# A change to a kernel

A Trainium2 kernel in raw Bass. Each change is traced through the code before it is run; then its result is given, and at the end why.

## The inputs

From the reference program:

~~~python
D_MODEL = 1024
BATCH = 1
SEQ = 2048
DEPTH = 1
MEM_LEN = 256
SB_HEADS = 4
SB_HEAD_DIM = 128
SB_WIDTH = SB_HEADS * SB_HEAD_DIM
Q_BLOCK = 128
POOL_WINDOWS = (2, 4, 8, 16)
POOL_GROUPS = 4
POOL_GROUP_DIM = 128
POOL_WIDTH = POOL_GROUPS * POOL_GROUP_DIM
LRU_BLOCKS = 8
LRU_BLOCK_DIM = 64
LRU_WIDTH = LRU_BLOCKS * LRU_BLOCK_DIM
CONV_WIDTH = 4
LRU_C = 8.0
XA_HEADS = 4
XA_HEAD_DIM = 128
XA_WIDTH = XA_HEADS * XA_HEAD_DIM
N_BRANCH = 4
BRANCH_WIDTH = 512
DN_ALPHA = (2 * DEPTH) ** 0.25
DN_BETA = (8 * DEPTH) ** -0.25
LN_EPS = 1e-5
SPLIT_SIZES = (SB_WIDTH, SB_WIDTH, SB_WIDTH, SB_WIDTH, POOL_WIDTH, POOL_WIDTH, LRU_WIDTH, LRU_WIDTH, XA_WIDTH, XA_WIDTH, N_BRANCH * D_MODEL)
IN_WIDTH = 10 * 512 + N_BRANCH * D_MODEL
kernel_name = 'hybrid_stickbreak_pool_rglru_memxattn'
_drawn_inputs = setup_inputs
def setup_inputs(seed: int = 0) -> dict:
    key = jax.random.key(seed)
    ks = jax.random.split(key, 20)
    f32 = jnp.float32
    nrm = lambda k, shape, fan_in, mult=1.0: jax.random.normal(k, shape, f32) * (fan_in ** -0.5) * mult
    x = jax.random.normal(ks[0], (BATCH, SEQ, D_MODEL), f32)
    mem = jax.random.normal(ks[1], (BATCH, MEM_LEN, D_MODEL), f32)
    w_in = nrm(ks[2], (DEPTH, D_MODEL, IN_WIDTH), D_MODEL)
    w_pool = nrm(ks[3], (DEPTH, POOL_GROUPS, POOL_GROUP_DIM, POOL_GROUP_DIM), POOL_GROUP_DIM)
    pool_scale = 1.0 + 0.02 * jax.random.normal(ks[4], (DEPTH, POOL_WIDTH), f32)
    conv_w = nrm(ks[5], (DEPTH, CONV_WIDTH, LRU_WIDTH), CONV_WIDTH)
    conv_b = 0.01 * jax.random.normal(ks[6], (DEPTH, LRU_WIDTH), f32)
    w_rg = nrm(ks[7], (DEPTH, LRU_BLOCKS, LRU_BLOCK_DIM, LRU_BLOCK_DIM), LRU_BLOCK_DIM)
    b_rg = 0.01 * jax.random.normal(ks[8], (DEPTH, LRU_WIDTH), f32)
    w_ig = nrm(ks[9], (DEPTH, LRU_BLOCKS, LRU_BLOCK_DIM, LRU_BLOCK_DIM), LRU_BLOCK_DIM)
    b_ig = 0.01 * jax.random.normal(ks[10], (DEPTH, LRU_WIDTH), f32)
    a_c = jax.random.uniform(ks[11], (DEPTH, LRU_WIDTH), f32, minval=0.9, maxval=0.999)
    sig = a_c ** (1.0 / LRU_C)
    lru_L = jnp.log(sig) - jnp.log1p(-sig)
    w_mem_kv = nrm(ks[12], (DEPTH, D_MODEL, 2 * XA_WIDTH), D_MODEL)
    w_branch = nrm(ks[13], (DEPTH, N_BRANCH, BRANCH_WIDTH, D_MODEL), BRANCH_WIDTH, DN_BETA)
    w_out = nrm(ks[14], (DEPTH, D_MODEL, D_MODEL), D_MODEL, DN_BETA)
    ln_g = 1.0 + 0.02 * jax.random.normal(ks[15], (DEPTH, D_MODEL), f32)
    ln_b = 0.02 * jax.random.normal(ks[16], (DEPTH, D_MODEL), f32)
    return {'x': x, 'mem': mem, 'w_in': w_in, 'w_pool': w_pool, 'pool_scale': pool_scale,
            'conv_w': conv_w, 'conv_b': conv_b, 'w_rg': w_rg, 'b_rg': b_rg, 'w_ig': w_ig, 'b_ig': b_ig,
            'lru_L': lru_L, 'w_mem_kv': w_mem_kv, 'w_branch': w_branch, 'w_out': w_out,
            'ln_g': ln_g, 'ln_b': ln_b}
def setup_inputs(seed=0):
    import zlib
    import numpy as np
    out = dict(_drawn_inputs(seed))
    spreads = {}
    factors = {'mem': 6.048,
     'pool_scale': 200.0,
     'conv_b': 200.0,
     'b_rg': 200.0,
     'b_ig': 200.0,
     'w_mem_kv': 5.701,
     'ln_g': 23.431,
     'ln_b': 23.421,
     'conv_w': 25.984,
     'w_rg': 64.0,
     'w_ig': 37.592,
     'lru_L': 44.536}
    for name, (base, spread) in spreads.items():
        noise = np.random.default_rng([zlib.crc32(name.encode()), seed]).standard_normal(out[name].shape)
        drawn = base * np.exp(spread * noise) if base else spread * noise
        out[name] = __import__('jax').numpy.asarray(drawn.astype(out[name].dtype))
    for name, factor in factors.items():
        out[name] = (out[name] * factor).astype(out[name].dtype)
    return out
~~~

## The kernel

This version passes the check below. Parts that the changes do not touch are left out, as marked.

~~~python
from contextlib import ExitStack
import concourse.bass as bass
from concourse import mybir
F32 = mybir.dt.float32
F32R = mybir.dt.float32r
ALU = mybir.AluOpType
ACT = mybir.ActivationFunctionType
AX_X = mybir.AxisListType.X
P = 128
SEQ = 2048
D = 1024
MEM = 256
HALVES = 2
T = SEQ // HALVES
C = 512
# ... lines 16 to 52 left out
BLOCKS = C // P
# ... lines 54 to 58 left out
def wait_if(engine, semaphore, count):
    if count > 0:
        engine.wait_ge(semaphore, count)
# ... lines 62 to 69 left out
STEPS = [steps_of(h) for h in range(HALVES)]
# ... lines 71 to 102 left out
def build(nc, xt, xrow, memt, w8, w4, wgate, wpool, prm, cst, ln_g, ln_b, out):
    with ExitStack() as ctx:
# ... lines 105 to 108 left out
        def sem(name):
            return ctx.enter_context(nc.semaphore(name))
# ... lines 111 to 117 left out
        R = 148
# ... lines 119 to 142 left out
        REST = at("REST", R + 32, [BLOCKS, C + 2])
        WTH = at("WTH", R + 40.03125, [2, BLOCKS, HALF], F32R)
        KC = [at(f"KC{i}", R + 48.03125 + 4 * i, [2, C], F32R) for i in range(2)]
        KEEP = at("KEEP", R + 56.03125, [2, C + 2])
# ... lines 147 to 151 left out
        PS = [at(f"PS{i}", R + 32 + 4.0625 * i, [HALO + T]) for i in range(2)]
        PLH = at("PLH", R + 40.125, [T], F32R)
        PLL = at("PLL", R + 44.125, [T], F32R)
        PU = at("PU", R + 48.25, [HALO + T])
        PG = [at(f"PG{i}", R + 52.3125 + 4 * i, [T]) for i in range(2)]
        WPR = at("WPR", R, [HEADS, P])
        WPH = at("WPH", R + 2, [HEADS, P], F32R)
        WPL = at("WPL", R + 28, [HEADS, P], F32R)
        LI_ = [at(f"LI{i}", R + k, [T]) for i, k in enumerate((0, 4, 44.03125))]
        LR_ = [at(f"LR{i}", R + k, [T]) for i, k in enumerate((28, 8, 52.0625))]
        LI, LR = [LI_[i] for i in (0, 1, 0, 2)], [LR_[i] for i in (0, 1, 0, 2)]
        XC = [at(f"XC{i}", R + 32 + 4 * i, [T]) for i in range(2)]
        LU_ = [at(f"LU{i}", R + k, [4 + T]) for i, k in enumerate((48.03125, 40))]
        LG = [at(f"LG{i}", R + 52.0625 + 4 * i, [T]) for i in range(2)]
        LA, LT = at("LA", R + 60.0625, [T]), at("LT", R + 64.0625, [T])
        WGR = at("WGR", R + 68.25, [2, P])
        XQH = at("XQH", R + 32, [T], F32R)
        PR = [at(f"PR{c}", R + 36 + 4 * c, [C // P, MEM]) for c in range(NC)]
        PTH = [at(f"PTH{c}", R + k, [MEM // P, C], F32R) for c, k in enumerate((44, 60.25))]
        PTL = [at(f"PTL{c}", R + k, [MEM // P, C], F32R) for c, k in enumerate((0, 64.25))]
        XQL = at("XQL", R + 48, [T], F32R)
        XQR = at("XQR", R + 48, [T])
        AG = [at(f"AG{i}", R + 52 + 4 * i, [T]) for i in range(2)]
        KM = [at(f"KM{i}", R + 68.25 + i, [MEM], F32R) for i in range(2)]
        VM = [at(f"VM{i}", R + k, [MEM // P, P], F32R) for i, k in enumerate((70.25, 28))]
        WO = [[at(f"WO{i}H", 32 * i, [KD, C], F32R), at(f"WO{i}L", 32 * i + 16, [KD, C], F32R)] for i in range(2)]
        MERGED = at("MERGED", 64, [FT, T])
        MH = [at(f"MH{i}", 96 + 4 * i, [KD, P], F32R) for i in range(2)]
        ML = [at(f"ML{i}", 104 + 4 * i, [KD, P], F32R) for i in range(2)]
        LNG = at("LNG", R + 28, [D])
        LNB = at("LNB", R + 16, [D])
        RES = [at(f"RES{i}", R + k, [D]) for i, k in enumerate((20, 64.25, 24))]
        OR = [at(f"OR{i}", k, [KD, P]) for i, k in enumerate((112, 116, 120, 134, 124, 138, 128, 142))]
        XBE = {b: at(f"XBE{b}", R + k, [2, C]) for b, k in ((T3, 0), (T3 + 1, 12), (T1, 4), (T1 + 1, 8))}
        XRAW = [at(f"XRAW{j}", R + 32 + 8 * j, [2, T]) for j in range(KD // 2)]
        CRAW = at("CRAW", 96, [C_ALL])
        MW = at("MW", 32, [MEM_TILES, KD, P])
        MRAW = at("MRAW", R + 8, [KD, MEM])
        KMA = [at(f"KMA{i}", R + 24 + 4 * i, [HEADS, MEM], F32R) for i in range(2)]
        VMA = [at(f"VMA{i}", R + k, [HEADS, MEM // P, P], F32R) for i, k in enumerate((16, 64.25))]
        pk_q = nc.dram_tensor("pk_q", (HALVES, HEADS, P, T), F32).ap()
        pk_k = nc.dram_tensor("pk_k", (HEADS, P, SEQ // C, 2, C), F32).ap()
        pk_v = nc.dram_tensor("pk_v", (HEADS, P, SEQ // P, 2, P), F32).ap()
        pk_y = nc.dram_tensor("pk_y", (2, P, T), F32).ap()
        pk_m = nc.dram_tensor("pk_m", (FT, P, T), F32).ap()
        km_keep = nc.dram_tensor("km_keep", (2, P, HEADS * MEM), F32).ap()
        vm_keep = nc.dram_tensor("vm_keep", (2, P, HEADS * MEM), F32).ap()
        def bank(name):
            return ctx.enter_context(nc.psum_tensor(name, [P, C], F32))
        J = [bank(f"J{i}") for i in range(3)]
        Z0, Z1, JX, ACC, OB = bank("Z0"), bank("Z1"), bank("JX"), bank("ACC"), bank("OB")
        ZB, TB_ = [Z0, Z1], [JX, ACC]
        BR = [[Z0, Z1], [ACC, OB]]
        KBANK = [ACC, OB, JX, J[2]]
        ROWS = J + [JX, Z0, Z1, ACC, OB]
        w_raw, w_hi, s_raw = [sem(f"w_raw{i}") for i in range(2)], sem("w_hi"), sem("s_raw")
        a_lo, s_lo, t_lo = sem("a_lo"), sem("s_lo"), sem("t_lo")
        pr_done, cp_done, ad_done = sem("pr_done"), sem("cp_done"), sem("ad_done")
        x_in, t_raw, x_hi, x_lo = [sem(f"x_in{i}") for i in range(KD // 2)], sem("t_raw"), sem("x_hi"), sem("x_lo")
        big_raw = [sem(f"big_raw{k}") for k in range(FT)]
        c_in, c_made, exp_l, small = sem("c_in"), sem("c_made"), sem("exp_l"), sem("small")
        m_in = [sem(f"m_in{i}") for i in range(2)]
        mk_hi, mk_kept = sem("mk_hi"), sem("mk_kept")
        mk_done, mk_free, mv_done, mv_free = sem("mk_done"), sem("mk_free"), sem("mv_done"), sem("mv_free")
        q_kept, k_kept, y_kept = sem("q_kept"), sem("k_kept"), sem("y_kept")
        v_kept = [sem("v_hi_kept"), sem("v_lo_kept")]
        k_hi, k_lo, q_in, q_hi, q_lo = sem("k_hi"), sem("k_lo"), sem("q_in"), sem("q_hi"), sem("q_lo")
# ... lines 219 to 225 stand in the diff
        b_raw, b_hi, b_lo = [sem(f"b_raw{i}") for i in range(2)], sem("b_hi"), sem("b_lo")
        branch_done, gate_sig, mu_done, merged = sem("branch_done"), sem("gate_sig"), sem("mu_done"), sem("merged")
        m_kept, mb_in, m_back = [sem(f"m_kept{i}") for i in range(2)], [sem(f"mb_in{i}") for i in range(2)], sem("m_back")
        pw_in, pw_hi, pw_lo = sem("pw_in"), sem("pw_hi"), sem("pw_lo")
        pl_f, pl_hi, pl_lo, mix_done = sem("pl_f"), sem("pl_hi"), sem("pl_lo"), sem("mix_done")
        gw_in, xc_act, xc_f = sem("gw_in"), sem("xc_act"), sem("xc_f")
        gates_done, l_sig, l_act = sem("gates_done"), sem("l_sig"), sem("l_act")
        l_var, l_root = sem("l_var"), sem("l_root")
        km_back, vm_back, xq_hi, xq_lo = sem("km_back"), sem("vm_back"), sem("xq_hi"), sem("xq_lo")
        sc_done, pt_hi, mx_done, ex_done = sem("sc_done"), sem("pt_hi"), sem("mx_done"), sem("ex_done")
        nm_done, tr_done, pt_done, xo_done = sem("nm_done"), sem("tr_done"), sem("pt_done"), sem("xo_done")
        wo_hi = sem("wo_hi")
        wo_dve, wo_pool = sem("wo_dve"), sem("wo_pool")
        mt_hi, mt_lod, mt_lop = sem("mt_hi"), sem("mt_lod"), sem("mt_lop")
        row_done, row_free, stat_done = sem("row_done"), sem("row_free"), sem("stat_done")
        xr_in, ln_in, var_done, std_done = [sem(f"xr_in{i}") for i in range(3)], sem("ln_in"), sem("var_done"), sem("std_done")
        inv_done, scaled, o_ready, o_rest = sem("inv_done"), sem("scaled"), sem("o_ready"), sem("o_rest")
        o_out = [sem(f"o_out{i}") for i in range(3)]
        LN = [SM2[:, 32 + 8 * i:40 + 8 * i] for i in range(2)]
        L_MEAN, L_VAR, L_STD, L_INV = 0, 1, 2, 3
        GLAST = HALVES * PAIRS - 1
        S_END = [first_step(half, HEADS) for half in range(HALVES)]
        G_END = [first_group(half, HEADS) for half in range(HALVES)]
        def y_count(half, n, h=KB):
            return half * NB * KB * NC + (n * KB + h) * NC
        def f_count(half, n, f=FT):
            return (half * NB + n) * FT + f
        def add_count(half, n, f=FT):
            return (half * (NB - 1) + n - 1) * FT + f
        def wait_kept(engine, half, n, f):
            engine.wait_ge(m_kept[f % 2], 16 * (half * 14 + n * 4 + f // 2 + 1))
        def quiet(g):
            return LRU0 <= g % PAIRS <= M2
        def raw_block(k, c):
            return XRAW[k // 2][:, :, c * C:(c + 1) * C]
        def sum_of(half, u):
            if half and u in (T2, T2 + 1):
                return raw_block(2 * (u - T2), 1)
            return XBE[u][:] if half and u in XBE else XBS[u][:]
        def unit(half, u):
            return raw_block(*PLAIN[u]) if u in PLAIN else sum_of(half, u), XBH[u][:], XBL[u][:]
        def row_number(t, part):
            return 2 * t + part if t < TB - 2 else 2 * (TB - 2) + 2 * part + t - (TB - 2)
        def places(half, of):
            return of[half], of[half + 1], of[(half + 2) % 3]
        def dest(g):
            kind, n, i = stage_of(g)
            if kind == "head":
                q, k, v = places(g // PAIRS, ST)
                return (v[:, ::-1], q[:]) if i % 2 else (q[:], k[:, ::-1])
            if kind == "merge":
                return GT[2 * i % 4][:], GT[(2 * i + 1) % 4][:]
            if kind == "pool":
                return PU[:, HALO:], PG[i % 2][:]
            if kind == "lru":
                return LU_[i % 2][:, 4:], LG[i % 2][:]
            return XQR[:], AG[i % 2][:]
        block = ctx.enter_context(nc.Block())
        @block.sync
        def _(sp):
            def load_w(g, p):
                if g > GLAST:
                    return
                wait_if(sp, s_raw, 4 * g)
                wait_if(sp, t_lo if p else a_lo, g)
                sp.dma_start(RAW[p][:], w8[MEM_TILES + 2 * (g % PAIRS) + p]).then_inc(w_raw[p], 16)
            def load_b(half, n, i):
# ... lines 293 to 318 left out
            def load_k(half, h, i):
# ... lines 320 to 322 left out
                wait_if(sp, z_done, BLOCKS * (n - 1))
# ... lines 324 to 410 left out
            def merge(half, n):
# ... lines 412 to 420 left out
                if n == 0:
                    sp.wait_ge(z_done, S_END[half])
# ... lines 423 to 549 left out
        def _(pe):
# ... lines 551 to 577 left out
                    wait_if(pe, ad_done, 4 * (g - 1) + 3)
                    wait_if(pe, cp_done, 4 * (g - 1) + 4)
                elif i == 4:
                    wait_if(pe, ad_done, 4 * (g - 1) + 4)
                    if g == 0:
                        pe.wait_ge(mk_free, HEADS)
                elif i == 6:
                    pe.wait_ge(cp_done, 4 * g + 1)
                elif i == 8:
                    pe.wait_ge(s_lo, 2 * g + 2)
                    pe.wait_ge(cp_done, 4 * g + 2)
                elif i == 10:
                    pe.wait_ge(cp_done, 4 * g + 3)
                elif i == 12:
                    pe.wait_ge(t_lo, g + 1)
                    pe.wait_ge(ad_done, 4 * g + 1)
                to, w, w0 = ((a, ONE, 0), (c, SUMMED, 0), (d, ONE, 4), (a, SUMMED, 4), (c, SUMMED, 8), (a, SUMMED, 12),
                             (d, TWO, 0))[i // 2]
                mm = block_product(to, w, w0 + i % 2 * 2, i, i in (0, 2, 4, 12), ks)
                if ks[-1] == 0:
                    return
                if i % 2:
                    mm.then_inc(pr_done, 1)
                if l < 2 * HEADS and l % 2 and i in (10, 12):
                    turn(g, 0 if i == 10 else 1)
            def turn(g, part):
                hh = g // PAIRS * HEADS + g % PAIRS // 2
                v, c = places(g // PAIRS, ST)[2], J[(g + 1) % 2]
                if part:
                    pe.wait_ge(v_blk, 2 * hh + 1)
                else:
                    pe.wait_ge(ad_done, 4 * g + 2)
                for j in range(4):
                    mm = nc.tensor.transpose(c[:, j * P:(j + 1) * P], v[:, (4 * part + j) * P:(4 * part + j + 1) * P],
                                             IDENT[:])
                mm.then_inc(v_tr, 1)
            def pair(g, inside={}):
                for i in range(PIECES):
                    if i in inside:
                        inside[i]()
                    piece(g, i)
            for h in range(HEADS):
                pe.wait_ge(big_raw[h], 16)
                for k in range(KD):
                    if h == 0 and k % (KD // 2) == 0:
                        pe.wait_ge(m_in[2 * k // KD], 16)
                    mm = nc.tensor.matmul(KBANK[h][:, 0:MEM], MW[:, h, k, :], MRAW[:, k, :], start=k == 0,
                                          stop=k == KD - 1)
                mm.then_inc(mk_done, 1)
            def memory_all_values():
                for k in range(HEADS, MEM_TILES):
                    pe.wait_ge(big_raw[k], 16)
                for m in range(MEM // P):
                    to = BR[0][m][:].rearrange("p (h d) -> p h d", h=HEADS)
                    for k in range(KD):
                        mm = nc.tensor.matmul(to, MRAW[:, k, m * P:(m + 1) * P], MW[:, HEADS:, k, :], start=k == 0,
                                              stop=k == KD - 1)
                    mm.then_inc(mv_done, 1)
                pe.wait_ge(c_made, CONSTANTS)
            def scores(half, h, s):
                gs = first_step(half, h) + s
                c, k, j, a, diag, end = STEPS[half][s]
                n = gs // BLOCKS
                if s == 0:
                    pe.wait_ge(q_lo, half * HEADS + h + 1)
                    pe.wait_ge(mk_free, HEADS)
                    pe.wait_ge(mv_free, MEM // P)
# ... lines 645 to 651 stand in the diff
            def turned(half, h, s):
                gs = first_step(half, h) + s
                c, k, j, a, diag, end = STEPS[half][s]
                pe.wait_ge(w_done, gs + 1)
                wait_if(pe, wt_lo, gs - 1)
                n = C - a
                for b in range(n // P):
                    w = REST[:, j, n - P * (b + 1):n - P * b]
                    mm = nc.tensor.transpose(TB_[gs % 2][:, b * P:(b + 1) * P], w, IDENT[:])
                mm.then_inc(wt_done, 1)
            def values(half, h, i):
                n, gp = first_group(half, h) + i // 2, 2 * first_group(half, h) + i
                c, k, j, a, diag, end = STEPS[half][2 * i]
                if diag and j == 0:
                    wait_if(pe, y_f, y_count(half, 0, h) + c)
                pe.wait_ge(wt_lo, 2 * (gp + 1))
                pe.wait_ge(v_in, 16 * (n + 1))
                blocks = j + 2 if diag else BLOCKS
                for b in range(blocks):
                    q = P if diag and b == j + 1 else 0
                    mm = pass3(OB[:, j * P + q:j * P + HALF], (VC[:, BLOCKS - 1 - b, 0, :], VC[:, BLOCKS - 1 - b, 1, :]),
                               (WTH[:, gp % 2, b, q:HALF], WTL[:, gp % 2, b, q:HALF]), diag and j == 0 and b == 0)
                mm.then_inc(pv_done, 1)
            def attention(half, h):
                ns, fill = NS[half], filling(half, h)
                for g, i in fill[:filled(half, h, -1)]:
                    piece(g, i)
                for s in range(ns + TAIL + 1):
                    if s < ns:
                        scores(half, h, s)
                    first = with_values(s) and s < ns + TAIL and s % BLOCKS != 0
                    if first:
                        values(half, h, 2 * ((s - TAIL - 2) // BLOCKS))
                    for k in range(halves_filled(half, h, s - 1), halves_filled(half, h, s)):
                        piece(*fill[k // 2], (k % 2,))
                    if with_values(s) and s < ns + TAIL and not first:
                        values(half, h, 2 * ((s - TAIL - 2) // BLOCKS) + 1)
                    if 0 <= s - TURN < ns:
                        turned(half, h, s - TURN)
            def branch(half, n, i):
                for p in range(2):
                    f = 2 * i + p
                    pe.wait_ge(b_lo, f_count(half, n, f) + 1)
                    wait_if(pe, mu_done, f_count(half, n, f) - 1)
                    for k in range(KB):
                        if f == 0:
                            pe.wait_ge(y_lo, (half * NB + n) * KB + k + 1)
                        for m, (w, y) in enumerate(((BH, YH), (BH, YL), (BL, YH))):
                            for c in range(NC):
                                mm = nc.tensor.matmul(BR[p][c][:], w[p][:, k, :], y[k][:, c * C:(c + 1) * C],
                                                      start=(k == 0 and m == 0), stop=(k == KB - 1 and m == 2))
                    mm.then_inc(branch_done, 1)
            def merge(half, n, inside={}):
                g0 = half * PAIRS + (M0, M1, M2, M3)[n]
                if n:
                    pair(g0, inside)
                for i in range(1, 4):
                    pair(g0 + i)
                    branch(half, n, i - 1)
                branch(half, n, 3)
            def mixing(half, h):
                pe.wait_ge(pl_lo, half * HEADS + h + 1)
                pe.wait_ge(pw_lo, half + 1)
                pe.wait_ge(mu_done, f_count(half, 0))
                wait_if(pe, y_f, y_count(half, 1, h))
                for c in range(NC):
                    s = slice(c * C, (c + 1) * C)
# ... lines 719 to 819 left out
        def _(act):
# ... lines 821 to 936 left out
                hh = g // PAIRS * HEADS + g % PAIRS // 2
                act.wait_ge(v_tr, 2 * hh + part + 1)
                nc.scalar.copy(places(g // PAIRS, STL)[2][:, part * C:(part + 1) * C], J[(g + 1) % 2][:]).then_inc(v_hi, 1)
            def split_keys(g):
                half, h = g // PAIRS, g % PAIRS // 2
                act.wait_ge(ad_done, 4 * g)
                if h >= 2:
                    act.wait_ge(y_kept, 16 * (2 * half + h - 1))
                elif half and h:
                    act.wait_ge(o_ready, TB * half)
                nc.scalar.copy(KHT[h % 2][:], places(half, ST)[1][:]).then_inc(k_hi, 1)
            def pair(g, after={}):
                for i in range(PIECES):
                    piece(g, i)
                    if i in after:
                        after[i]()
            def silu_of(half, n, h, g, raw):
                wait_if(act, branch_done, f_count(half, n - 1) if n else half * NB * FT)
                act.wait_ge(ad_done, 4 * g + 4)
                nc.scalar.activation(Y[h if n else 2 + h % 2][:], raw, ACT.Tanh, scale=0.5).then_inc(sig, 1)
            def unit_hi(half, u):
                raw, hi, lo = unit(half, u)
                if u in PLAIN:
                    act.wait_ge(x_in[PLAIN[u][0] // 2], 16 * (half + 1))
                else:
                    act.wait_ge(t_raw, 8 * half + SUM_ORDER[half].index(u) + 1)
                if half == 0 and u == T4:
                    act.wait_ge(c_made, CONSTANTS)
                if u in PLAIN:
                    if half == 0:
                        if u in (B22, B22 + 1):
                            act.wait_ge(mv_done, MEM // P)
                    elif u in (B21, B21 + 1):
                        act.wait_ge(mt_lop, 6 * half)
                    else:
                        act.wait_ge(row_done, 2 * TB * half - (2 if u in (B11, B11 + 1) else 0))
                elif half:
                    if u in (T3, T3 + 1):
                        act.wait_ge(mt_lop, 6 * half)
                    elif u not in (T4, T4 + 1):
                        act.wait_ge(row_done, 2 * TB * half - (2 if u in (T1, T1 + 1) else 0))
                nc.scalar.copy(hi, raw).then_inc(x_hi, 1)
            def keys_of(h):
                act.wait_ge(mk_done, h + 1)
                nc.scalar.copy(KMA[0][:, h, :], KBANK[h][:, 0:MEM]).then_inc(mk_hi, 1)
            keys_of(0)
            keys_of(1)
            first_tile(0)
            sums_of(0, False)
            unit_hi(0, 0)
            unit_hi(0, 1)
            keys_of(2)
            keys_of(3)
            unit_hi(0, 2)
            unit_hi(0, 3)
            act.wait_ge(c_in, 32)
            for dst, col, n in ((IDENT, C_ID, P), (NEVER, C_NEVER, P)):
                nc.scalar.copy(dst[:], CRAW[:, col:col + n]).then_inc(c_made, 1)
            nc.scalar.copy(COUNT[:].rearrange("p a b -> p (a b)"), CRAW[:, C_CNT:C_ALL]).then_inc(c_made, 1)
            unit_hi(0, 4)
            unit_hi(0, 5)
            def shares(half, h, s):
                gs = first_step(half, h) + s
                c, k, j, a, diag, end = STEPS[half][s]
                act.wait_ge(z_done, gs + 1)
                if diag:
                    act.wait_ge(z_masked, diagonals(half, h, s))
# ... lines 1004 to 1010 stand in the diff
                gs = first_step(half, h) + s
                c, k, j, a, diag, end = STEPS[half][s]
                n = j + 1 if diag else BLOCKS
                act.wait_ge(wt_done, gs + 1)
                wait_if(act, pv_done, gs // 2 - 1)
                nc.scalar.copy(WTH[:, gs // 2 % 2, 0:n, j % 2 * P:(j % 2 + 1) * P], TB_[gs % 2][:, 0:n * P].rearrange("p (b q) -> p b q", q=P)
                               ).then_inc(wt_hi, 1)
            def load_queries(half, h):
                act.wait_ge(q_kept, 16 * (half * HEADS + h + 1))
                wait_if(act, z_done, first_step(half, h))
                if h == 0:
                    act.wait_ge(x_lo, NU * (half + 1))
                    act.wait_ge(mk_kept, 64)
                    wait_if(act, o_out[2], 16 * 2 * half)
                act.dma_start(QR[:], pk_q[half, h]).then_inc(q_in, 16)
            def split_queries(half, h):
                act.wait_ge(q_in, 16 * (half * HEADS + h + 1))
                if h == 0:
                    wait_if(act, o_out[0], 16 * 3 * half)
                nc.scalar.mul(QH[:], QR[:], SCALE).then_inc(q_hi, 1)
            def attention(half, h):
                ns, fill = NS[half], filling(half, h)
                split_queries(half, h)
                if h == 0:
                    table(SET_SIGMOID)
                act.wait_ge(k_kept, 32 * (half * HEADS + h + 1))
                silu_of(half, 0, h, half * PAIRS + 2 * h + 1, places(half, ST)[0][:])
                for g, i in fill[:filled(half, h, -1)]:
                    piece(g, i)
                for s in range(ns + TAIL + 1):
                    if 0 <= s - TURN - 1 < ns:
                        turned_hi(half, h, s - TURN - 1)
                    if s < ns:
                        shares(half, h, s)
                    if s == ns and h + 1 < HEADS:
                        load_queries(half, h + 1)
                    if s:
                        for g, i in fill[filled(half, h, s - 2):filled(half, h, s - 1)]:
                            piece(g, i)
            def split_b(half, n, f):
                act.wait_ge(b_raw[f % 2], 16 * (f_count(half, n, f) // 2 + 1))
                wait_if(act, branch_done, f_count(half, n, f) - 1)
                if f < 2 and n == 0:
                    act.wait_ge(z_done, S_END[half])
                elif f < 2:
                    act.wait_ge(sil, (half * NB + n + 1) * KB)
                    if n == 2:
                        act.wait_ge(y_f, y_count(half, n))
                nc.scalar.copy(BH[f % 2][:], BRAW[f % 2][:]).then_inc(b_hi, 1)
            def gate(g, p):
                act.wait_ge(ad_done, 4 * g + 2 + 2 * p)
                d = dest(g)[p]
                nc.scalar.activation(d, d, ACT.Tanh, scale=0.5).then_inc(gate_sig, 1)
            def split_y(half, n, heads=range(KB)):
                act.wait_ge(y_f, y_count(half, n, 3 if len(heads) < KB and heads[0] == 0 else KB))
                if n == 0:
                    act.wait_ge(y_back, 32 * (half + 1))
                if n == 3:
                    act.wait_ge(xo_done, NC * HEADS * (half + 1))
                if n == 2 and heads[0] == 0:
                    act.wait_ge(gates_done, 2 * HEADS * (half + 1))
                for h in heads:
                    nc.scalar.copy(YH[h][:], Y[h][:]).then_inc(y_hi, 1)
            def split_out(half, k):
                act.wait_ge(big_raw[k], 16 * (half + 2))
                act.wait_ge(pr_done, PRODUCTS * PAIRS * (half + 1))
                nc.scalar.copy(WO[k // 4][0][:, :, (k % 4) * P:(k % 4 + 1) * P], OR[k][:]).then_inc(wo_hi, 1)
# ... lines 1078 to 1280 left out
        def _(dve):
# ... lines 1282 to 1384 left out
                        after[i]()
            def silu(half, n, h, raw):
                dve.wait_ge(sig, (half * NB + n) * KB + h + 1)
                y = Y[h if n else 2 + h % 2][:]
                V_.scalar_tensor_tensor(y, y, 1.0, raw, ALU.add, ALU.mult).then_inc(sil, 1)
            def keys_rest(h):
                dve.wait_ge(mk_hi, h + 1)
                V_.tensor_tensor(KMA[1][:, h, :], KBANK[h][:, 0:MEM], KMA[0][:, h, :].bitcast(F32),
                                 ALU.subtract).then_inc(mk_free, 1)
            def first_sums(second):
                a11, a12, a21, a22 = RAW[0][:, 0:4], RAW[0][:, 4:8], RAW[1][:, 0:4], RAW[1][:, 4:8]
                if not second:
                    dve.wait_ge(w_raw[1], 16)
                    V_.tensor_tensor(SR[:, 0:4], a21, a22, ALU.add).then_inc(s_raw, 1)
                    dve.wait_ge(s_raw, 1)
                    V_.tensor_tensor(SR[:, 4:8], SR[:, 0:4], a11, ALU.subtract).then_inc(s_raw, 1)
                    dve.wait_ge(s_raw, 2)
                    V_.tensor_tensor(SR[:, 8:12], a12, SR[:, 4:8], ALU.subtract).then_inc(s_raw, 1)
                else:
                    V_.tensor_tensor(SR[:, 12:16], a11, a21, ALU.subtract).then_inc(s_raw, 1)
            keys_rest(0)
            keys_rest(1)
            rest_of_first(0)
            first_sums(False)
            rest_of_sums(0, False)
            unit_lo(0, 0)
            x_sum(0, T1)
            unit_lo(0, 1)
            x_sum(0, T1 + 1)
            unit_lo(0, 2)
            unit_lo(0, 3)
            keys_rest(2)
            keys_rest(3)
            first_sums(True)
            unit_lo(0, 4)
            unit_lo(0, 5)
            for u in SUM_ORDER[0][2:7]:
                x_sum(0, u)
            L = PRM[:, :, P_NSP]
            dve.wait_ge(c_in, 32)
            link(V_.tensor_scalar(SM[:, KB:2 * KB], L, -1.0, None, ALU.mult))
            link(V_.tensor_tensor(SM[:, 0:KB], SM[:, KB:2 * KB], L, ALU.max))
            def decay_rates():
                dve.wait_ge(exp_l, 1)
                e, t, r, u, acc = (SM2[:, KB * i:KB * (i + 1)] for i in range(5))
                link(V_.tensor_copy(e, SM[:, KB:2 * KB]))
                link(V_.tensor_scalar(t, e, 2.0, None, ALU.add))
                link(V_.reciprocal(r, t))
                link(V_.tensor_tensor(t, e, r, ALU.mult))
                link(V_.tensor_tensor(u, t, t, ALU.mult))
                link(V_.memset(acc, 1.0 / 19.0))
                for k in range(17, 0, -2):
                    link(V_.tensor_tensor(acc, acc, u, ALU.mult))
                    link(V_.tensor_scalar(acc, acc, 1.0 / k, None, ALU.add))
                link(V_.tensor_tensor(acc, acc, t, ALU.mult))
                link(V_.tensor_scalar(acc, acc, -2.0 * LRU_C, None, ALU.mult))
                link(V_.tensor_scalar(e, L, 0.0, LRU_C, ALU.min, ALU.mult))
                link(V_.tensor_tensor(PRM[:, :, P_NSP], acc, e, ALU.add))
                link(V_.tensor_scalar(PRM[:, :, P_NSPH], PRM[:, :, P_NSP], 0.5, None, ALU.mult))
                link(V_.tensor_scalar(PRM[:, :, P_BR:P_BI + 1], PRM[:, :, P_BR:P_BI + 1], 0.5, None, ALU.mult))
                link(V_.memset(HSTATE[:], 0.0))
            def masked(half, h, s):
                gs = first_step(half, h) + s
                a = STEPS[half][s][3]
                dve.wait_ge(z_done, gs + 1)
                z = ZB[gs % 2][:, 0:P]
                V_.tensor_tensor(z, z, NEVER[:], ALU.add).then_inc(z_masked, 1)
# ... lines 1452 to 1465 stand in the diff
                n, p, q = j + 1 if diag else BLOCKS, gs // 2 % 2, slice(j % 2 * P, (j % 2 + 1) * P)
                dve.wait_ge(wt_hi, gs + 1)
                wait_if(dve, pv_done, gs // 2 - 1)
                V_.tensor_tensor(WTL[:, p, 0:n, q], TB_[gs % 2][:, 0:n * P].rearrange("p (b q) -> p b q", q=P),
                                 WTH[:, p, 0:n, q].bitcast(F32), ALU.subtract).then_inc(wt_lo, 1)
            def output(half, h, c):
                dve.wait_ge(pv_done, 2 * (first_group(half, h) + (ENDS[half][c] + 1) // BLOCKS))
                dve.wait_ge(sil, half * NB * KB + h + 1)
                y = Y[2 + h % 2][:, c * C:(c + 1) * C]
                V_.tensor_tensor(y, OB[:], y, ALU.mult).then_inc(y_f, 1)
            def rest_queries(half, h):
                dve.wait_ge(q_hi, half * HEADS + h + 1)
                V_.scalar_tensor_tensor(QL[:], QR[:], SCALE, QH[:].bitcast(F32), ALU.mult, ALU.subtract
                                        ).then_inc(q_lo, 1)
            def attention(half, h):
                ns, fill = NS[half], filling(half, h)
                rest_queries(half, h)
                if h == 0:
                    V_.memset(KEEP[:, :, 0:1], 1.0).then_inc(ones_made, 1)
                if h:
                    output(half, h - 1, 1)
                silu(half, 0, h, places(half, ST)[0][:])
                for g, i in fill[:filled(half, h, -1)]:
                    piece(g, i)
                for s in range(ns + TAIL + 1):
                    if 1 <= s <= ns:
                        remainder(half, h, s - 1)
                    if s < ns and STEPS[half][s][4]:
                        masked(half, h, s)
                    if 0 <= s - TURN - 1 < ns:
                        turned_lo(half, h, s - TURN - 1)
                    if s == ENDS[half][0] + TAIL + 1:
                        output(half, h, 0)
                    if s:
                        for g, i in fill[filled(half, h, s - 2):filled(half, h, s - 1)]:
                            piece(g, i)
            def gated(half, n, f):
                dve.wait_ge(branch_done, f_count(half, n, f) + 1)
                dve.wait_ge(gate_sig, f_count(half, n, f) + 1)
                if n == 0 and f >= 2:
                    wait_kept(dve, half, n, f - 2)
                for c in range(NC):
                    s = slice(c * C, (c + 1) * C)
                    to = GT[f % 4][:, s] if n else MB[f % 2][:, s]
                    mm = V_.scalar_tensor_tensor(to, GT[f % 4][:, s], 1.0, BR[f % 2][c][:], ALU.add, ALU.mult)
                mm.then_inc(mu_done, 1)
            def add(half, n, f):
                if n == 0:
                    return
                dve.wait_ge(mu_done, f_count(half, n, f) + 1)
                dve.wait_ge(mb_in[f % 2], 16 * (half * 12 + (n - 1) * 4 + f // 2 + 1))
                wait_if(dve, merged, add_count(half, n, f))
                to = MERGED[:, f, :] if n == NB - 1 and f >= KEPT else MB[f % 2][:]
                V_.tensor_tensor(to, MB[f % 2][:], GT[f % 4][:], ALU.add).then_inc(merged, 1)
            def rest_y(half, n, heads=range(KB)):
                for h in heads:
                    dve.wait_ge(y_hi, (half * NB + n) * KB + h + 1)
                    V_.tensor_tensor(YL[h][:], Y[h][:], YH[h][:].bitcast(F32), ALU.subtract).then_inc(y_lo, 1)
            def merge(half, n, after={}):
                g0 = half * PAIRS + (M0, M1, M2, M3)[n]
                if n:
                    pair(g0, after)
                hooks = {5: lambda: rest_y(half, n)}
                if n == 2:
                    hooks = {1: lambda: recur(half, HEADS - 1),
                             5: lambda: (recurred(half, HEADS - 1), rest_y(half, n, (1,))),
                             9: lambda: (rest_y(half, n, (2, 3)), rest_of_first(g0 + 2))}
# ... lines 1533 to 1576 left out
            def differences(half, h):
                cur, dst = PS[h % 2], PS[POOL_OUT[h]]
                if half == 0:
                    link(V_.tensor_tensor(SM2[:, 0:HALO], cur[:, HALO:2 * HALO], COUNT[:, h, :], ALU.mult))
                    link(V_.tensor_tensor(dst[:, HALO:2 * HALO], SM2[:, 0:HALO], PU[:, HALO:2 * HALO], ALU.subtract))
                a = 2 * HALO if half == 0 else HALO
                V_.scalar_tensor_tensor(dst[:, a:], cur[:, a:], 1.0 / WINDOWS[h], PU[:, a:], ALU.mult,
                                        ALU.subtract).then_inc(pl_f, 1)
            def mixed(half, h):
                dve.wait_ge(mix_done, half * HEADS + h + 1)
                dve.wait_ge(sil, (half * NB + 1) * KB + h + 1)
                for c in range(NC):
                    y = Y[h][:, c * C:(c + 1) * C]
                    V_.scalar_tensor_tensor(y, [Z0, Z1][c][:], PRM[:, h, P_SCALE:P_SCALE + 1], y, ALU.mult, ALU.mult
                                            ).then_inc(y_f, 1)
            def convolve(half, h):
                xc, LU = XC[h % 2], LU_[h % 2]
                dve.wait_ge(xc_act, 3 * (half * HEADS + h) + 3)
                for j in range(1, TAPS):
                    mm = V_.scalar_tensor_tensor(xc[:], LU[:, 1 + j:1 + j + T], PRM[:, h, j:j + 1], xc[:], ALU.mult,
# ... lines 1597 to 1600 left out
            def variance(half, h):
# ... lines 1602 to 1604 left out
                V_.scalar_tensor_tensor(r, r, 1.0, LT[:], ALU.add, ALU.mult).then_inc(l_var, 1)
            def input_gate(half, h):
# ... lines 1607 to 1609 left out
                link(V_.scalar_tensor_tensor(LI[h][:], LI[h][:], 1.0, XC[h % 2][:], ALU.add, ALU.mult))
            def recur(half, h):
# ... lines 1612 to 1614 left out
                link(V_.scalar_tensor_tensor(r, r, 0.5 * ROOT_DOWN, LI[h][:], ALU.mult, ALU.mult))
                link(V_.tensor_copy(SM2[:, 0:1], HSTATE[:, h:h + 1]))
                link(V_.tensor_tensor_scan(LT[:], LA[:], r, SM2[:, 0:1], ALU.mult, ALU.add))
                link(V_.tensor_copy(HSTATE[:, h:h + 1], LT[:, T - 1:T]))
            def recurred(half, h):
                dve.wait_ge(sil, (half * NB + 2) * KB + h + 1)
                for c in range(NC):
                    s = slice(c * C, (c + 1) * C)
                    V_.tensor_tensor(Y[h][:, s], LT[:, s], Y[h][:, s], ALU.mult).then_inc(y_f, 1)
# ... lines 1624 to 1632 left out
            def memory_norm(half, h):
                hh = half * HEADS + h
                for c in range(NC):
# ... lines 1636 to 1638 left out
                    for t in range(C // P):
                        V_.tensor_scalar(PR[c][:, t, :], PR[c][:, t, :], SM[:, m + 12 + t:m + 13 + t], None,
                                         ALU.mult).then_inc(nm_done, 1)
            def memory_queries(half, h):
                dve.wait_ge(xq_hi, half * HEADS + h + 1)
                V_.scalar_tensor_tensor(XQL[:], XQR[:], SCALE, XQH[:].bitcast(F32), ALU.mult, ALU.subtract
# ... lines 1645 to 1655 left out
            def memory_output(half, h):
                hh = half * HEADS + h
                for c in range(NC):
# ... lines 1659 to 1661 left out
                    V_.tensor_tensor(y, BR[1][c][:], y, ALU.mult).then_inc(y_f, 1)
# ... lines 1663 to 1668 left out
            def residual(half, t, part):
# ... lines 1670 to 1672 left out
                V_.scalar_tensor_tensor(RES[t % 3][:, s], RES[t % 3][:, s], ROWS_UP * ALPHA, ROWS[(2 * t + part) % 8][:],
                                        ALU.mult, ALU.add).then_inc(row_free, 1)
                dve.wait_ge(row_free, n)
                V_.bn_stats(STATS[:, t, 6 * part:6 * part + 6], RES[t % 3][:, s]).then_inc(stat_done, 1)
            def centred(half, t):
# ... lines 1678 to 1683 left out
                link(V_.scalar_tensor_tensor(RES[t % 3][:], RES[t % 3][:], ln[:, L_MEAN:L_MEAN + 1], LNG[:],
                                             ALU.subtract, ALU.mult))
            def normed(half, t):
# ... lines 1687 to 1691 left out
                V_.scalar_tensor_tensor(RES[t % 3][:, 0:n], RES[t % 3][:, 0:n], ln[:, L_INV:L_INV + 1], LNB[:, 0:n],
                                        ALU.mult, ALU.add).then_inc(o_ready, 1)
# ... lines 1694 to 1780 left out
        def _(pool):
# ... lines 1782 to 1833 left out
            def weights(half, h, s):
                gs = first_step(half, h) + s
                c, k, j, a, diag, end = STEPS[half][s]
                n = C - a
                pool.wait_ge(share_done, gs + 1)
                pool.wait_ge(scan_done, gs + 1)
                w = REST[:, j, 0:n]
                G_.tensor_tensor(w, w, SHARE[gs % 2][:, 0:n], ALU.mult).then_inc(w_done, 1)
# ... lines 1842 to 1981 left out
~~~

## The check

Each version is built for the chip and then run in the instruction-level simulator with its race detector on. The run must end, and the outputs must be finite and agree with the reference within bounds. A version can fail by a data race, a semaphore race, a deadlock, NaN or inf, wrong values, a read of memory that it has not written, or a refusal by the build. The simulator fills memory that was never written with NaN and refuses most reads of bytes that still belong to an earlier tile.

## Change 1, to the kernel above

~~~diff
--- before.py
+++ after.py
@@ -219,7 +219,7 @@
         k_in, v_in = [sem(f"k_in{i}") for i in range(2)], sem("v_in")
         y_back = sem("y_back")
         v_tr, v_hi, v_blk = sem("v_tr"), sem("v_hi"), sem("v_blk")
-        z_done, z_masked, rest_done, share_done = sem("z_done"), sem("z_masked"), sem("rest_done"), sem("share_done")
+        z_done, z_masked, share_done = sem("z_done"), sem("z_masked"), sem("share_done")
         scan_done, w_done, ones_made = sem("scan_done"), sem("w_done"), sem("ones_made")
         wt_done, wt_hi, wt_lo, pv_done = sem("wt_done"), sem("wt_hi"), sem("wt_lo"), sem("pv_done")
         sig, sil, y_f, y_hi, y_lo = sem("sig"), sem("sil"), sem("y_f"), sem("y_hi"), sem("y_lo")
@@ -645,7 +645,7 @@
                     wait_if(pe, row_free, 2 * TB * half)
                 if j == 0:
                     pe.wait_ge(k_in[n % 2], 16 * (n // 2 + 1))
-                wait_if(pe, share_done, gs - 1)
+                wait_if(pe, scan_done, gs - 1)
                 q = slice(c * C + j * P, c * C + (j + 1) * P)
                 pass3(ZB[gs % 2][:, 0:C - a], (QH[:, q], QL[:, q]), (KC[n % 2][:, 0, a:C], KC[n % 2][:, 1, a:C]), True
                       ).then_inc(z_done, 1)
@@ -1004,7 +1004,7 @@
                 n = C - a
                 wait_if(act, scan_done, gs - 1)
                 nc.scalar.activation(KEEP[:, gs % 2, 1:n + 1], ZB[gs % 2][:, 0:n], ACT.Sigmoid, scale=-1.0
-                                     ).then_inc(rest_done, 1)
+                                     )
                 wait_if(act, w_done, gs - 1)
                 nc.scalar.activation(SHARE[gs % 2][:, 0:n], ZB[gs % 2][:, 0:n], ACT.Sigmoid).then_inc(share_done, 1)
             def turned_hi(half, h, s):
@@ -1452,14 +1452,14 @@
             def remainder(half, h, s):
                 gs = first_step(half, h) + s
                 c, k, j, a, diag, end = STEPS[half][s]
-                dve.wait_ge(rest_done, gs + 1)
+                dve.wait_ge(share_done, gs + 1)
                 n, before = C - a, C - STEPS[half][s - BLOCKS][3]
                 if h == 0 and s < 2:
                     dve.wait_ge(ones_made, half + 1)
                 wait_if(dve, wt_done, gs - BLOCKS + 1)
-                g = KEEP[:, gs % 2, 0:n + 1]
-                V_.tensor_tensor_scan(REST[:, j, 0:n + 1], g, g, 1.0 if diag else REST[:, j, before:before + 1], ALU.mult,
-                                      ALU.min).then_inc(scan_done, 1)
+                V_.tensor_tensor_scan(REST[:, j, 0:n + 1], KEEP[:, gs % 2, 0:n + 1], ZB[gs % 2][:, 0:1].broadcast_to([P, n + 1]),
+                                      1.0 if diag else REST[:, j, before:before + 1], ALU.mult, ALU.bypass
+                                      ).then_inc(scan_done, 1)
             def turned_lo(half, h, s):
                 gs = first_step(half, h) + s
                 c, k, j, a, diag, end = STEPS[half][s]
~~~

### Trace

1. Hunks in order.
 - Names: semaphore `rest_done` is dropped from the list.
 - PE `scores`: the wait before writing `ZB[gs % 2]` (Z0/Z1) moves from `share_done` to `scan_done`, with the same count `gs - 1`.
 - ACT `shares`: the KEEP activation loses its increment.
 - DVE `remainder`: the wait becomes `share_done, gs + 1`. The second tensor of the scan changes from KEEP to column 0 of PSUM bank `ZB[gs % 2]` broadcast to `n + 1`. The second operation changes from `min` to `bypass`.

2. Remaining uses of the dropped name. In the printed lines `rest_done` stands in the declaration, the KEEP activation and the wait of `remainder`, and all three are altered. Pool `weights` waits on `share_done` and `scan_done`. The lines left out cannot be searched; no printed line keeps the old name.

3. Reuse of the score bank. The readers of `ZB[g % 2]` for step g are now KEEP (ACT), SHARE (ACT) and the scan (DVE). Can PE overwrite the bank while the scan reads it?
 - gs = 0 and 1: the counts are -1 and 0, so there is no wait. No earlier step has used either bank in this phase.
 - gs = 2: PE waits `scan_done >= 1`, so scan 0 is done before Z0 is rewritten.
 - gs = 9: PE waits for 8, which covers scans 0 to 7; step 7 is the previous user of Z1.

 Is ACT still covered? Scan 7 waited `share_done >= 8`, and SHARE 7 is the later of the two ACT reads of the bank. Waiting on `scan_done` therefore implies the old guarantee. Closed by `wait_if(pe, scan_done, gs - 1)` with the new DVE wait.

4. Bank collision between ACT and DVE. The Trainium skill's PSUM page says that two engines on one bank and quadrant collide even read against read. Does the scan of step g overlap ACT reads of the same bank? It starts only after `share_done >= g + 1`, when SHARE g is complete. The next ACT read of that bank is step g + 2, after `z_done >= g + 3`, which PE issues only after `scan_done >= g + 1`. Step g + 1 uses the other bank. For a diagonal step, `masked` writes the bank on DVE; ACT waits `z_masked` before KEEP, and the scan then waits for SHARE, so that write is also ordered before the scan's read of column 0. No overlap remains.

5. KEEP without its own increment. The scan reads columns 1 to n written by the first activation but waits on an increment of the second. The Trainium skill's PSUM page calls the ScalarE queue strict FIFO and says that updates attached to an engine instruction fire on its completion. The increment sits on SHARE, an engine instruction behind KEEP, not on a nop. The sequencer's `w_done` wait between them only delays SHARE. So `share_done = gs + 1` means KEEP gs is complete. Column 0 is ordered by `ones_made` for the first two steps, as before.

6. Last steps and later users of Z0/Z1. With `ns` steps, scans ns-2 and ns-1 have no following `scores` in the last head of a half. What stops `branch` from writing Z0/Z1 early? `turned(half, h, ns - 1)` on PE waits `w_done` for that step. Pool `weights` waited `scan_done, gs + 1` before raising it. PE reaches branch work after `attention`, so both scans have ended. For a following head, `scores(..., 0)` waits for scan gs-2, the preceding user of that bank. Closed by `pe.wait_ge(w_done, gs + 1)`.

7. Is there a cycle in the new waits?
 - Scan g needs share g.
 - Share g needs `w_done >= g - 1`, which is weights g-2.
 - Weights g-2 needs scan g-2 and share g-2.
 - PE scores g needs scan g-2, which is in DVE iteration s-1.

 Every edge goes to an older step. With s = 8: DVE iteration 8 does `remainder` 7, which needs share 7 and weights 5. If step 8 is diagonal, `masked` 8 then needs scores 8, which need scan 6 from DVE iteration 7. This closes.

8. The transpose link could close a longer loop. Scan g-2 waits `wt_done >= g - 5`, so turned g-6 must be issued. Before scores g, PE has issued turned g-1-TURN. That suffices for TURN up to 5. TURN is left out, so its value cannot be checked; the wait gives several steps of slack.

9. Output against the new PE wait. `output(half, h, 0)` on DVE waits for `values` from PE at iteration `ENDS + TAIL + 1`. Call it S. It comes after `remainder(S - 1)` and `masked(S)`. If PE produces those values in iteration S or S+1, the preceding scores need scans S-2 or S-1, and DVE has issued both before it blocks. No cycle. The exact position of `with_values` is left out, but both placements close.

10. Pool side. Scan g now waits for weights g-2 through share g. Pool's loop is left out, but `weights` itself waits only for older scans and shares. Work placed between calls cannot be followed; there is a distance of two steps.

11. Operands of the scan. Its tensor inputs are one in SBUF (KEEP) and one in PSUM (column 0). The VectorE limit of one PSUM tensor input holds, and a pointer scalar does not count. All three start at partition 0. The broadcast has step 0, so n + 1 = 513 elements never leave the 512-column bank. The output is `REST[:, j, 0:n+1]` in SBUF, inside its C + 2 columns. Column 0 of the bank is written by PE on every step, since `ZB[...][:, 0:C - a]` starts there, so it is never unwritten.

12. Value of the recurrence. Before: state = min(g * state, g). After, with bypass taking the product: state = g * state. The initial value is 1.0 or a previous product of sigmoids, so state stays in [0, 1]. Then g * state never exceeds g, rounded or not, and the min never altered anything. Examples: g = 1, state = 1 gives 1 both ways; g = 0.5, state = 0.25 gives 0.125 both ways. A masked score gives g near 1, again the same. If bypass instead passed data1, the state would be the score itself and the values wrong. The Trainium skill does not say which side bypass keeps in a scan; the usual reading is the first operand, here the product.

13. Weighing. No race or cycle follows from the printed waits. The riskiest new access is the DVE read of `ZB[gs % 2]` beside PE's rewrite two steps later, and it is closed by `wait_if(pe, scan_done, gs - 1)`. What remains is the meaning of `ALU.bypass` in the scan and the unseen Pool order and TURN. The forecast is a pass, with an equivalent recurrence and more serial timing.

Verdict before the run: it passes the check (chance of passing: 82 in 100).

### Result

The version passed the check. It also gave the right result on a Trainium2 chip.

## Why change 1 passed

A near version failed with a data race:

~~~text
PsumBankConflict: PSUM bank conflict (core 0): DVE READ(Z0) and the earlier Activation READ(Z0) both use PSUM bank 3, partitions 0-31, and nothing orders them: the earlier instruction is Activation instruction #54 and engine DVE is only synchronized with Activation instructions through #53.
Prior Instruction I-14612 : ACT Activation out=[dt.float32@SHARE0_129_set:[[512, 128], [1, 128]]] in=[dt.float32@Z0_set:[[512, 128], [1, 128]], 0, 1, 0] func=ActivationFunctionType.Sigmoid  update:S[share_done]++1
[cut]
~~~

From that version to this one:

~~~diff
--- before.py
+++ after.py
@@ -220,5 +220,5 @@
         y_back = sem("y_back")
         v_tr, v_hi, v_blk = sem("v_tr"), sem("v_hi"), sem("v_blk")
-        z_done, z_masked, rest_done, share_done = sem("z_done"), sem("z_masked"), sem("rest_done"), sem("share_done")
+        z_done, z_masked, share_done = sem("z_done"), sem("z_masked"), sem("share_done")
         scan_done, w_done, ones_made = sem("scan_done"), sem("w_done"), sem("ones_made")
         wt_done, wt_hi, wt_lo, pv_done = sem("wt_done"), sem("wt_hi"), sem("wt_lo"), sem("pv_done")
@@ -646,5 +646,4 @@
                 if j == 0:
                     pe.wait_ge(k_in[n % 2], 16 * (n // 2 + 1))
-                wait_if(pe, share_done, gs - 1)
                 wait_if(pe, scan_done, gs - 1)
                 q = slice(c * C + j * P, c * C + (j + 1) * P)
@@ -1006,5 +1005,5 @@
                 wait_if(act, scan_done, gs - 1)
                 nc.scalar.activation(KEEP[:, gs % 2, 1:n + 1], ZB[gs % 2][:, 0:n], ACT.Sigmoid, scale=-1.0
-                                     ).then_inc(rest_done, 1)
+                                     )
                 wait_if(act, w_done, gs - 1)
                 nc.scalar.activation(SHARE[gs % 2][:, 0:n], ZB[gs % 2][:, 0:n], ACT.Sigmoid).then_inc(share_done, 1)
@@ -1454,5 +1453,5 @@
                 gs = first_step(half, h) + s
                 c, k, j, a, diag, end = STEPS[half][s]
-                dve.wait_ge(rest_done, gs + 1)
+                dve.wait_ge(share_done, gs + 1)
                 n, before = C - a, C - STEPS[half][s - BLOCKS][3]
                 if h == 0 and s < 2:
~~~

The change adds a VectorE read of Z0/Z1 on every step. Before it, in these steps, VectorE touched the score bank only in `masked`, on diagonal steps, and ScalarE waits for that through `z_masked`. The scan's second input is now `ZB[gs % 2][:, 0:1]`, while two activations, KEEP then SHARE, read the same bank. The Trainium skill's PSUM page says two engines on one bank and quadrant collide, read against read included. What keeps them apart is `dve.wait_ge(share_done, gs + 1)`: SHARE is the later activation, so both reads have ended.

The near version waited on `rest_done`, raised by KEEP. Its message names a DVE read of Z0 against the SHARE0 activation, ScalarE instruction #54, with DVE synchronized only through #53, likely KEEP. The hunk that changes this wait is the cure. In the kernel before the change the same `rest_done` wait was safe because the scan took both inputs from KEEP in SBUF.

On the other side, `wait_if(pe, scan_done, gs - 1)` holds PE off the bank until the scan two steps back has ended. That scan waited for its own SHARE, so the dropped `share_done` wait on PE was redundant.

The values hold because the state stays in [0, 1]: g times the state never exceeds g, so the old `min` changed nothing.

The trace in hindsight. The forecast was right. Step 4 decided it, naming read against read and the SHARE wait that the near version lacked; step 3 closed PE's rewrite. Step 7 has false words: "Every edge goes to an older step". Its own first bullet, scan g on share g, stays within one step; share g on scores g does too. The order inside a step is acyclic, so its result stands. Step 3's list of readers leaves out `masked`, which on diagonal steps reads the bank on DVE as well as writing it; KEEP waits for it, so the closure stands.

Step 12 guessed that bypass keeps the product and that a masked score gives g near 1, with NEVER's value left out. The simulator pass settles bypass for the simulator; the separate right result on the chip supports it there. Steps 6, 8, 9 and 10 leaned on left-out TURN, TAIL, `with_values` or Pool order; the pass shows no deadlock there.

To carry over. When a VectorE instruction gains a PSUM operand that ScalarE also reads, even as a dummy input, check that its wait covers the last ScalarE read of that bank, and that PE's next write waits for the new reader.
